# A change to a kernel

A Trainium2 kernel in Tile. Each change is traced through the code before it is run; then its result is given, and at the end why.

## The inputs

From the reference program:

~~~python
D_MODEL = 1024
BATCH = 1
SEQ = 256
DEPTH = 2
D_FF = 2816
D_POOL = 256
POOL_WINDOWS = (2, 4, 8, 16)
POOL_GROUP = D_POOL // len(POOL_WINDOWS)
D_CONV = 256
CONV_WIDTH = 3
NA_HEADS = 8
NA_HEAD_DIM = 64
D_NA = NA_HEADS * NA_HEAD_DIM
D_MIX = D_POOL + D_CONV + D_NA
GRID_W = 64
NA_ROWS = 8
NA_COLS = 16
D_IN = D_POOL + 3 * D_CONV + 3 * D_NA
ALPHA = (2.0 * DEPTH) ** 0.25
BETA = (8.0 * DEPTH) ** -0.25
LN_EPS = 1e-5
NEG_INF = -1e30
N_MEM = 256
N_BRANCH = 3
NORM_EPS = 1e-6
MLA_HEADS = 8
MLA_NOPE = 64
MLA_ROPE = 32
MLA_V = 64
MLA_Q_RANK = 256
MLA_KV_RANK = 128
ROPE_THETA = 10000.0
Q_BLOCK = 128
MLA_W = MLA_HEADS * MLA_V
GLA_HEADS = 4
GLA_DK = 64
GLA_DV = 128
GLA_GATE_RANK = 16
GLA_GATE_NORM = 16.0
GLA_CHUNK = 64
GLA_W = GLA_HEADS * GLA_DV
RWKV_HEADS = 8
RWKV_N = 64
RWKV_DECAY_RANK = 64
RWKV_ICLR_RANK = 64
RWKV_GATE_RANK = 160
RWKV_GN_EPS = 64e-5
RWKV_W = RWKV_HEADS * RWKV_N
RWKV_COLS = 3 * RWKV_W + RWKV_DECAY_RANK + RWKV_ICLR_RANK + RWKV_GATE_RANK
def setup_inputs(seed=0):
    out = dict(first_inputs(seed))
    for name, value in second_inputs(seed + 1).items():
        if name != "x":
            out[name + "_2"] = value
    return out
def setup_inputs(seed=0):
    import zlib
    import numpy as np
    out = dict(_drawn_inputs(seed))
    spreads = {}
    factors = {'rpb': 8.0,
     'mla_q_norm_2': 5.692,
     'mla_kv_norm_2': 3.02,
     'rwkv_ln_b_2': 14.844,
     'gla_norm_2': 3.162,
     'rwkv_w_decay_2': 4.166,
     'rwkv_a0_2': 3.785,
     'rwkv_k_k_2': 3.687,
     'rwkv_k_a_2': 3.153,
     'rwkv_ln_w_2': 3.571}
    for name, (base, spread) in spreads.items():
        noise = np.random.default_rng([zlib.crc32(name.encode()), seed]).standard_normal(out[name].shape)
        drawn = base * np.exp(spread * noise) if base else spread * noise
        out[name] = __import__('jax').numpy.asarray(drawn.astype(out[name].dtype))
    for name, factor in factors.items():
        out[name] = (out[name] * factor).astype(out[name].dtype)
    return out
~~~

## The kernel

This version passes the check below. Parts that the changes do not touch are left out, as marked.

~~~python
import itertools
import math
from contextlib import ExitStack
import concourse.bass as bass
import concourse.tile as tile
from concourse import mybir
from concourse.masks import make_identity
F32 = mybir.dt.float32
F32R = mybir.dt.float32r
U8 = mybir.dt.uint8
I32 = mybir.dt.int32
AF = mybir.ActivationFunctionType
ALU = mybir.AluOpType
AX = mybir.AxisListType
P = 128
S = 256
D = 1024
L = 2
FF = 2816
NFC = 11
ALPHA = (2.0 * L) ** 0.25
POOL_WINDOWS = (2, 4, 8, 16)
NA_SLOTS = (0, 2, 1, 3, 4, 6, 5, 7)
# ... lines 24 to 30 stand in the diff
GN_EPS = 64e-5
DECAY = math.exp(-0.5)
TWO_PI = 2.0 * math.pi
GLA_LEVELS = (64, 32, 16, 8, 4, 2, 1)
class Split:
    def __init__(self, pool, tag, nk):
        self.hi = []
        self.lo = []
        for k in range(0, nk, 4):
            n = min(4, nk - k)
            self.hi.append(pool.tile([P, n, S], F32R, tag=tag, name="sp_hi"))
            self.lo.append(pool.tile([P, n, S], F32R, tag=tag, name="sp_lo"))
    def h(self, k, c=slice(0, S)):
        return self.hi[k // 4][:, k % 4, c]
    def l(self, k, c=slice(0, S)):
        return self.lo[k // 4][:, k % 4, c]
def tok(t):
    return slice(t * P, (t + 1) * P)
class Gen:
    def __init__(self, ctx, tc, A, out):
        self.tc = tc
        self.nc = tc.nc
        self.A = A
        self.out = out
        self.phase = lambda n, bufs, side="left": tc.tile_pool(name=n, bufs=bufs, side=side, reuse_waits="tile")
        pool = lambda n, **k: ctx.enter_context(tc.tile_pool(name=n, **k))
        self.const = pool("const", bufs=1)
        self.raw = pool("raw", bufs=4)
        self.wgt = pool("wgt", bufs=5)
# ... lines 60 to 66 left out
        self.ident = self.const.tile([P, P], F32, tag="ident", name="ident")
# ... lines 68 to 78 left out
    def ring(self, key, banks):
        self.rings[key] = itertools.cycle(banks)
# ... lines 81 to 84 left out
    def bank(self, key="mm", name="acc"):
        i = next(self.rings[key])
        return self.psum.tile([P, 512], F32, tag=f"b{i}", name=name)
    def trbank(self, name="tr"):
        return self.bank("tr", name)
    def pg(self, shape, dt=F32, name="pg"):
        return self.page.tile(shape, dt, tag="pg", name=name)
    def small(self, n, name="s"):
        return self.sm.tile([P, n], F32, tag=f"s{n}", name=name, bufs=6)
    def load(self, src, lo=True):
        nc = self.nc
        n = src.shape[-1]
        w = self.raw.tile([P, n], F32, tag="raw", name="w_raw")
        nc.sync.dma_start(out=w, in_=src)
        wh = self.wgt.tile([P, n], F32R, tag="wh", name="w_hi")
        nc.scalar.activation(out=wh, in_=w, func=AF.Copy)
        if not lo:
            return wh, None
        wl = self.wgt.tile([P, n], F32R, tag="wl", name="w_lo")
        nc.vector.tensor_tensor(out=wl, in0=w, in1=wh, op=ALU.subtract)
        return wh, wl
    def mm3(self, out, ah, al, bh, bl, start, stop):
        mm = self.nc.tensor.matmul
        mm(out, lhsT=ah, rhs=bh, start=start, stop=False)
        mm(out, lhsT=ah, rhs=bl, start=False, stop=False)
        mm(out, lhsT=al, rhs=bh, start=False, stop=stop)
    def split_from(self, ps, hi, lo):
        self.nc.scalar.activation(out=hi, in_=ps, func=AF.Copy)
        self.nc.vector.tensor_tensor(out=lo, in0=ps, in1=hi, op=ALU.subtract)
# ... lines 114 to 141 left out
        acc = [[None, None], [None, None]]
# ... lines 143 to 194 left out
            def h(k, c):
                return hs[k // 2][:, 0, k % 2, c]
            @staticmethod
            def l(k, c):
                return hs[k // 2][:, 1, k % 2, c]
        self.rowsplit_gemm(H, lambda k: dn[k * P : (k + 1) * P, :], 2 * NFC, post)
    def ln_post(self, c, eps, g, b, xs, g2=None):
# ... lines 202 to 232 left out
    def block1(self, layers=L, stages=3 * L, chain=True):
        A = self.A
        nc = self.nc
        xs = Split(self.px, "px", 8)
# ... lines 237 to 285 left out
        acc = [self.bank(), self.bank()]
# ... lines 287 to 298 left out
    def mixer1(self, l, xs):
        A = self.A
# ... lines 301 to 309 left out
        kT = self.pg([P, 4, S], name="kT")
        def keep(dst):
            def f(m0, acc):
                nc.scalar.copy(out=dst[:, m0 : m0 + 2], in_=acc.rearrange("p (i s) -> p i s", i=2))
            return f
# ... lines 315 to 363 left out
                    pT = self.sm.tile([P, 4, P], F32, tag="hf", name="pT", bufs=HF)
# ... lines 365 to 374 left out
            o = self.sm.tile([P, 512], F32, tag="hf", name="o", bufs=HF)
# ... lines 376 to 385 left out
        acc = self.bank()
# ... lines 387 to 405 left out
        gbT = self.sm.tile([P, 2, S], F32, tag="hf", name="gbT", bufs=HF)
        nc.scalar.copy(out=gbT, in_=gb.rearrange("p (m s) -> p m s", m=2))
# ... lines 408 to 410 left out
        rc = self.sm.tile([P, 2, S], F32, tag="hf", name="rc", bufs=HF)
        nc.sync.dma_start(out=rc, in_=A["pool_rc"])
        bd = self.sm.tile([P, 2, P], F32, tag="hf", name="bd", bufs=HF)
        nc.sync.dma_start(out=bd, in_=A["pool_bd"][l])
        pT = self.sm.tile([P, 2, S], F32, tag="hf", name="poolT", bufs=HF)
# ... lines 416 to 452 left out
        yc = self.sm.tile([P, 2, S], F32, tag="hf", name="ycT", bufs=HF)
# ... lines 454 to 465 left out
    def setup2(self):
        nc = self.nc
        A = self.A
        c = self.const.tile([P, CF_N], F32, tag="cf", name="cf")
        nc.scalar.dma_start(out=c, in_=A["cf"])
        self.cf = lambda n: c[:, CF[n][0] : CF[n][0] + CF[n][1]]
        u = self.const.tile([P, CU_N], U8, tag="cu", name="cu")
        ur = self.raw.tile([P, CU_N], F32, tag="raw", name="cu_raw")
# ... lines 474 to 492 left out
        c2 = 507.0 / 2.0**18
# ... lines 494 to 502 left out
        self.cs = self.const.tile([P, S], F32, tag="cs", name="cs")
        v.tensor_scalar(out=self.cs, in0=a, scalar1=self.cf("sign"), scalar2=None, op0=ALU.mult)
        v.memset(self.cs[0:64, :], 1.0)
    def hf(self, shape, dt=F32, name="hf"):
        return self.sm.tile(shape, dt, tag="hf", name=name, bufs=HF)
    def sumsq(self, src, acc, scale=1.0):
        n = src.shape[-1]
        j = self.hf([P, n], name="sq")
        self.nc.scalar.activation(out=j, in_=src, func=AF.Square, scale=scale, accum_out=acc)
    def pow_half(self, v, n, mul, add, name="rstd"):
        nc = self.nc
        a = self.small(n, "ve")
        nc.vector.tensor_scalar(out=a, in0=v, scalar1=mul, scalar2=add, op0=ALU.mult, op1=ALU.add)
        r = self.small(n, name)
        nc.gpsimd.tensor_tensor(out=r, in0=a, in1=self.mhalf[:, :n], op=ALU.pow)
        return r
# ... lines 519 to 530 left out
    def rms_post(self, scale, res, g, g2, xs, spill=None):
# ... lines 532 to 557 left out
    def block2(self, layers=L, stages=4 * L, xs=None):
        A = self.A
        nc = self.nc
        tc = self.tc
        done = 0
# ... lines 563 to 571 left out
                    spill = [self.dr.tile([P, D], F32, tag=f"xs{t}", name="xs") for t in range(2)]
# ... lines 573 to 605 left out
    def ws(self, out, w, base, width, m, xs, nk):
        per = w[0][0].shape[-1] // width
        for k in range(nk):
            wh, wl = w[k // per]
            o = (k % per) * width + base
            self.mm3(out, wh[:, o : o + m], wl[:, o : o + m], xs.h(k), xs.l(k), k == 0, k == nk - 1)
    def shift(self, z, acc, mu, omu):
        nc = self.nc
        nc.scalar.activation(out=z, in_=acc, func=AF.Copy, scale=omu)
        nc.vector.scalar_tensor_tensor(
            out=z[:, 1:S], in0=acc[:, 0 : S - 1], scalar=mu, in1=z[:, 1:S], op0=ALU.mult, op1=ALU.add
        )
# ... lines 618 to 620 left out
        live = [[start, gen, prio, None] for gen, prio, start in threads]
# ... lines 622 to 644 left out
    def done(self, name):
        self.fresh.append(name)
    def mixer2(self, l, xs, ph):
# ... lines 648 to 655 stand in the diff
        rp = inner.enter_context(self.phase("rp", 1, "right"))
        self.mt = lambda shape, tag, bufs=1, dt=F32, name=None: mp.tile(shape, dt, tag=tag, name=name or tag, bufs=bufs)
        self.wk = lambda shape, name, dt=F32: mp.tile(shape, dt, tag="wk", name=name, bufs=WK)
# ... lines 659 to 664 stand in the diff
        self.run([
# ... lines 666 to 683 left out
    def rw_prep(self):
        A = self.A
        nc = self.nc
        V, SC, PE = nc.vector, nc.scalar, nc.tensor
        rt, l, xs, cf = self.rt, self.l, self.xs2, self.cf
        rv = self.rv = rt([P, 31], "rv")
        nc.scalar.dma_start(out=rv, in_=A["rv"][l])
        omu = rt([P, 15], "omu")
        V.tensor_scalar(out=omu, in0=rv[:, 0:15], scalar1=-1.0, scalar2=1.0, op0=ALU.mult, op1=ALU.add)
        ha = rt([P, 8], "ha")
        V.tensor_scalar(out=ha[:, 0:4], in0=rv[:, 15:19], scalar1=0.5, scalar2=None, op0=ALU.mult)
# ... lines 695 to 771 stand in the diff
            V.scalar_tensor_tensor(
                out=ll, in0=c3(th), scalar=1.0, in1=lh.bitcast(F32), op0=ALU.add, op1=ALU.subtract
            )
            yield 2.5
            acc = self.bank("rp")
            for c in range(2):
                PE.matmul(acc[:, c * S : (c + 1) * S], lhsT=lh[:, c], rhs=self.tri, start=True, stop=False)
                PE.matmul(acc[:, c * S : (c + 1) * S], lhsT=ll[:, c], rhs=self.tri, start=False, stop=True)
# ... lines 780 to 786 stand in the diff
            V.tensor_tensor(out=f[:, 1:2], in0=f[:, 0:1], in1=AR[:, 0, 1, P - 1 : P], op=ALU.mult)
# ... lines 788 to 798 stand in the diff
            BK = rt([P, 2, 2, P], "BK", 2)
            V.tensor_tensor(out=BK[:, :, 0], in0=c3(b1), in1=EI, op=ALU.mult)
# ... lines 801 to 831 left out
        def finish(j):
            yield f"rc{j}"
            Y, Vn, bon = self.Y.pop(j)
            rw = W.pop(j)
            G = self.bank("rp")
            for t in range(2):
                g = G[:, t * P : (t + 1) * P]
                PE.matmul(g, lhsT=sg0[:, tok(t)], rhs=rw[:, 2, :], start=True, stop=False)
                PE.matmul(g, lhsT=sg1[32:64, tok(t)], rhs=rw[32:64, 1, :], start=False, stop=True)
            st = rt([P, 4, 6], "st")
            mv = rt([P, 4, 2], "mv")
            for i in range(4):
                V.bn_stats(out=st[:, i], in_=Y[:, i * 64 : (i + 1) * 64])
            for i in range(4):
                V.bn_aggr(out=mv[:, i], in_=st[:, i])
            ve = rt([P, 4], "ve")
            V.tensor_scalar(out=ve, in0=mv[:, :, 1], scalar1=GN_EPS, scalar2=None, op0=ALU.add)
# ... lines 849 to 886 left out
    def rw_chain(self):
        nc = self.nc
        V, SC, PE = nc.vector, nc.scalar, nc.tensor
        rt, cf, cu = self.rt, self.cf, self.cu
        X = XT = None
        for j in range(4):
            yield f"rp{j}"
            AR, BK, Vn, Bn, bon, f = self.pairs.pop(j)
            MT = self.MT
            for c in range(2):
                for e in range(2):
# ... lines 898 to 905 left out
                    V.copy_predicated(
# ... lines 907 to 953 stand in the diff
            for c in range(2):
                rb, ub = acc[:, 3 * P * c : 3 * P * c + P], acc[:, P : 2 * P]
                if c:
                    PE.matmul(rb, lhsT=AR[:, 1, 0, :], rhs=Sb, start=True, stop=False)
                for e in range(2):
                    h = slice(e * 64, e * 64 + 64)
                    PE.matmul(rb[:, h], lhsT=MT[e][:, c, 2, :], rhs=Vn[:, c, h], start=c == 0, stop=c == 0 or e == 1)
                rh = rt([P, P], "rh")
# ... lines 962 to 968 stand in the diff
                if c:
                    PE.matmul(yc, lhsT=AR[:, 1, 1, :], rhs=Sb, start=True, stop=False)
                for e in range(2):
                    h = slice(c * P + e * 64, c * P + e * 64 + 64)
                    hv = slice(e * 64, e * 64 + 64)
# ... lines 974 to 990 left out
    def attn2(self):
        yield from self.mla()
        yield from self.gla()
    def mla(self):
        A = self.A
# ... lines 996 to 1032 stand in the diff
            kq = self.wk([P, 2, 2, S], "mla_kq")
            wh, wl = self.load(A["mla_kq"][l, g])
            nc.gpsimd.tensor_copy(kq[64:128, 0], self.krot[64:128, :].unsqueeze(1).to_broadcast([64, 2, S]))
# ... lines 1036 to 1055 left out
            for t in range(2):
# ... lines 1057 to 1075 left out
                rs = self.small(2, "rs2")
                V.reciprocal(rs, sm)
                res.append((s, rs))
# ... lines 1079 to 1109 stand in the diff
            self.split_from(tr[:, 0:S], oa.h(g), oa.l(g))
            yield 1.0
# ... lines 1112 to 1118 left out
        self.oa = oa
        self.done("oa")
        yield 0.5
    def gla(self):
        A = self.A
        nc = self.nc
# ... lines 1125 to 1147 stand in the diff
        V.scalar_tensor_tensor(out=e, in0=zs, scalar=-1.0, in1=zs, op0=ALU.mult, op1=ALU.min)
        SC.activation(out=e, in_=e, func=AF.Exp)
        SC.activation(out=e, in_=e, func=AF.Ln, bias=1.0)
        V.scalar_tensor_tensor(out=e, in0=zs, scalar=0.0, in1=e, op0=ALU.min, op1=ALU.subtract)
# ... lines 1152 to 1156 left out
        for dst, o, n in ((R, 0, 1024), (R1, 1024, 512)):
            raw = self.raw.tile([P, n], F32, tag="raw", name="gla_raw")
# ... lines 1159 to 1162 left out
        V.tensor_tensor(out=qk, in0=gqT, in1=kT, op=ALU.mult)
        acc = self.bank()
        for t in range(2):
            for j in range(2):
                PE.matmul(
                    acc[:, 4 * t + 2 * j : 4 * t + 2 * j + 2], lhsT=qk[:, j, tok(t)], rhs=cf("sel2"), start=True, stop=True
                )
        dk = self.small(8, "dk")
# ... lines 1171 to 1177 stand in the diff
            for half in range(2):
                rhs = R[:, 0:512] if half == 0 else (R[:, 512:1024] if t == 0 else R1)
                acc = self.bank()
                lc = slice(j * P, (j + 1) * P)
                PE.matmul(acc, lhsT=lah[:, t, lc], rhs=rhs, start=True, stop=False)
                PE.matmul(acc, lhsT=lal[:, t, lc], rhs=rhs, start=False, stop=True)
                SC.activation(
                    out=E[:, 4 * half : 4 * half + 4], in_=acc.rearrange("p (a t) -> p a t", a=4), func=AF.Exp,
                    scale=1.0 / 16.0,
# ... lines 1187 to 1227 left out
        for t in range(2):
# ... lines 1229 to 1258 left out
            if t == 0:
                yield "boa"
                ob = self.oT()
            self.transpose_split(o, ob, 0, t, 4)
            yield 6.0
        self.ob = ob
        self.done("ob")
        yield 0.5
    def fill2(self):
        A = self.A
# ... lines 1269 to 1316 stand in the diff
        acc = [self.bank("ff"), self.bank("ff")]
        for u, src in enumerate(units):
            wh, wl = self.load(src)
            for t in range(2):
                for kk in range(kpu):
                    k = u * kpu + kk
                    s = slice(kk * width, (kk + 1) * width)
                    self.mm3(
                        acc[t][:, :width], xs.h(k, tok(t)), xs.l(k, tok(t)), wh[:, s], wl[:, s], k == 0, k == 7
                    )
            yield DTF
        for t in range(2):
            consume(t, acc[t])
    def branch(self, i, n, os):
        nc = self.nc
        c = slice(n * 512, (n + 1) * 512)
        acc = [self.bank("ff"), self.bank("ff")]
        for u in range(2):
            wh, wl = self.load(self.A["w_branch"][self.l, i, n, u])
            for t in range(2):
                for kk in range(2):
                    k = 2 * u + kk
                    s = slice(kk * 512, (kk + 1) * 512)
                    self.mm3(acc[t], os.h(k, tok(t)), os.l(k, tok(t)), wh[:, s], wl[:, s], k == 0, k == 3)
            yield DTF
        for t in range(2):
            m = self.merged[t][:, c]
# ... lines 1344 to 1350 stand in the diff
        A = self.A
        nc = self.nc
        tc = self.tc
        V, SC, PE = nc.vector, nc.scalar, nc.tensor
# ... lines 1355 to 1367 left out
        kT = [mp.tile([P, 4, S], F32, tag="kT", name="kT", bufs=2) for _ in range(2)]
        qT = [mp.tile([P, 4, S], F32, tag="qT", name="qT", bufs=2) for _ in range(2)]
        vn = [mp.tile([P, D], F32, tag="vn", name="vn", bufs=2) for _ in range(2)]
        def keep(dst):
            def f(m0, acc):
                SC.copy(out=dst[:, m0 : m0 + 2], in_=acc.rearrange("p (i s) -> p i s", i=2))
            return f
# ... lines 1375 to 1378 left out
        pT = [mp.tile([P, 4, S], F32, tag="pT", name="pT", bufs=2) for _ in range(2)]
# ... lines 1380 to 1415 left out
        os = Split_of(op, "oT", 8, 4)
# ... lines 1417 to 1447 left out
def pack_chunks(w, width=512):
    import numpy as np
    *lead, k, n = w.shape
    kpu = 1024 // width
    a = w.reshape(*lead, k // (P * kpu), kpu, P, n // width, width)
    nl = len(lead)
    a = a.transpose(*range(nl), nl + 3, nl + 0, nl + 2, nl + 1, nl + 4)
    return np.ascontiguousarray(a).reshape(*lead, n // width, k // (P * kpu), P, kpu * width)
def layouts(inp):
# ... lines 1457 to 1475 left out
    cs = np.clip(c - 8, 0, 64 - 16)
# ... lines 1477 to 1504 left out
    o["ffn_out2"] = inp["w_ffn_out_2"]
    sizes = (256, 128, 32, 256, 256, 512, 512, 16, 512, 512, 512, 64, 64, 160, 3072)
    cq, ckv, kr, gq, gk, gv, gg, ga, zr, zk, zv, xw, xa, xg, gl = np.split(inp["w_in_2"], np.cumsum(sizes)[:-1], axis=2)
    zero16 = np.zeros((L, D, 16), f)
# ... lines 1509 to 1515 stand in the diff
    o["winE"] = pack_units(np.concatenate([gq[..., 128:], gk], axis=2), 384, 2)[:, 0]
    o["winF"] = pack_chunks(gg)[:, 0]
    o["winG"] = pack_chunks(gl)
    g = np.concatenate([inp["mla_q_norm_2"], inp["mla_kv_norm_2"]], axis=1)
    o["mla_g"] = g
    q = inp["mla_w_uq_2"].reshape(L, 256, 8, 96)
    q = np.concatenate([q, q[..., 80:96], q[..., 64:80]], axis=3).reshape(L, 256, 1024)
    q = pack_units(q, 256, 2)[:, :, 0]
    kv = inp["mla_w_ukv_2"].reshape(L, 128, 8, 128)
# ... lines 1525 to 1531 stand in the diff
    col = lambda a: a.reshape(L, -1, P).transpose(0, 2, 1)
    rv[:, :, 0:12] = col(mu[:, :1536])
    rv[:, :, 12] = mu[:, 1536:1664]
    rv[:, :, 13] = mu[:, 1664:1792]
    rv[:, 32:64, 14] = mu[:, 1792:1824]
    for i, n in enumerate(("a0", "k_k", "k_a", "r_k")):
        rv[:, :, 15 + 4 * i : 19 + 4 * i] = col(inp[f"rwkv_{n}_2"])
# ... lines 1539 to 1547 stand in the diff
    o["rw_ln"] = np.ascontiguousarray(ln.transpose(0, 2, 1, 3))
    wb = inp["w_branch_2"].reshape(L, 3, 512, D)
    o["w_branch"] = pack_chunks(wb)
    o["w_out2"] = inp["w_out_2"]
# ... lines 1552 to 1576 left out
    dup = np.zeros((P, 64))
# ... lines 1578 to 1585 left out
    lev = []
# ... lines 1587 to 1631 left out
        xs = g.block1()
        g.block2(xs=xs)
# ... lines 1634 to 1636 left out
~~~

## The check

Each version is built for the chip and then run in the instruction-level simulator with its race detector on. The run must end, and the outputs must be finite and agree with the reference within bounds. A version can fail by a data race, a semaphore race, a deadlock, NaN or inf, wrong values, a read of memory that it has not written, or a refusal by the build. The simulator fills memory that was never written with NaN and refuses most reads of bytes that still belong to an earlier tile. Tile gives a tile its slot at its first write; tiles of one tag take their slots in the order in which the code first writes them, while other ready work may be reordered; a deadlock over slots is found when the kernel is built.

## Change 1, to the kernel above

~~~diff
--- before.py
+++ after.py
@@ -24,7 +24,7 @@
 SKEW = 3
 HF = 6
 WK = 7
-DTF = 6.0
+DTF = 4.0
 T0F = 0.0
 PR = (300, 200, 100, 0)
 NORM_EPS = 1e-6
@@ -648,8 +648,8 @@
         nc = self.nc
         self.ring("ch", (4, 5))
         self.ring("rp", (2,))
-        self.ring("ff", (3, 6))
-        self.ring("mm", (0, 1, 7))
+        self.ring("ff", (3, 6, 7))
+        self.ring("mm", (0, 1))
         self.rings["tr"] = self.rings["mm"]
         inner = ExitStack()
         mp = ph.enter_context(self.phase("mp", 1, "right"))
@@ -659,6 +659,9 @@
         self.rt = lambda shape, tag, bufs=1, dt=F32: rp.tile(shape, dt, tag=tag, name=tag, bufs=bufs)
         self.l = l
         self.xs2 = xs
+        self.pairs = {}
+        self.Y = {}
+        self.z = {}
         self.merged = [self.mt([P, D], "merged", 2) for _ in range(2)]
         self.oc = Split_of(mp, "oc", 4, 2)
         self.oT = lambda: Split_of(mp, "oT", 4, 2)
@@ -695,77 +698,38 @@
         V.tensor_scalar(out=ha[:, 4:8], in0=rv[:, 23:27], scalar1=0.5, scalar2=None, op0=ALU.mult)
         cka = rt([P, 4], "cka")
         V.tensor_scalar(out=cka, in0=rv[:, 23:27], scalar1=-0.5, scalar2=1.0, op0=ALU.mult, op1=ALU.add)
-        wC = [self.load(A["winC"][l, u]) for u in range(4)]
-        acc = self.bank("rp")
-        self.ws(acc[:, 0:S], wC, 0, 512, P, xs, 8)
-        self.ws(acc[:, S : 2 * S], wC, 128, 512, P, xs, 8)
-        zwa = rt([P, S], "zwa")
-        self.shift(zwa, acc[:, 0:S], rv[:, 12:13], omu[:, 12:13])
-        sg0 = rt([P, S], "sg0")
-        self.shift(sg0, acc[:, S : 2 * S], rv[:, 13:14], omu[:, 13:14])
-        twx = rt([65, S], "twx")
-        V.memset(twx[64:65, :], 1.0)
-        SC.activation(out=twx[0:64, :], in_=zwa[0:64, :], func=AF.Tanh)
-        yield 8.0
-        acc = self.bank("ch")
-        misc = acc[:, 0:S]
-        self.ws(misc, wC, 256, 512, P, xs, 8)
-        self.ws(acc[:, S : 2 * S], wC, 384, 512, P, xs, 8)
-        af = self.af = self.mt([64, S], "af")
-        V.memset(af[0:32, :], 1.0)
-        SC.copy(out=af[0:16, :], in_=misc[0:16, :])
-        kz = self.hf([P, S], name="kz")
-        V.tensor_tensor(out=kz[64:128, :], in0=misc[64:128, :], in1=self.cs[64:128, :], op=ALU.mult)
-        sg1 = af
-        self.shift(sg1[32:64, :], misc[32:64, :], rv[32:64, 14:15], omu[32:64, 14:15])
-        self.gqT = self.mt([P, 2, S], "gqT")
-        SC.activation(out=self.gqT[:, 0], in_=acc[:, S : 2 * S], func=AF.Copy, scale=0.125)
-        kb = self.bank("ch")
-        PE.matmul(kb[64:128, 0:S], lhsT=cf("dup")[64:128, :], rhs=kz[64:128, :], start=True, stop=True)
-        self.krot = self.mt([P, S], "krot")
-        SC.copy(out=self.krot[64:128, :], in_=kb[64:128, 0:S])
+        self.omu = omu
+        self.done("rv")
+        yield 0.1
+        yield "vec"
+        zwa, sg0, sg1 = self.zwa, self.sg0, self.af
+        SC.activation(out=zwa[0:64, :], in_=zwa[0:64, :], func=AF.Tanh)
         for s in (sg0, sg1[32:64, :]):
             SC.activation(out=s, in_=s, func=AF.Tanh, scale=0.5)
             V.tensor_scalar(out=s, in0=s, scalar1=1.0, scalar2=None, op0=ALU.add)
-        self.done("misc")
-        yield 8.0
         MT = self.MT = [rt([P, 2, 4, P], f"MT{e}") for e in range(2)]
         for e in range(2):
             nc.gpsimd.memset(MT[e], 0.0)
-        self.pairs = {}
-        self.Y = {}
         tmp = lambda name: rt([P, S], "tmp", 6)
         c3 = lambda a: a.rearrange("p (c t) -> p c t", c=2)
         KS = -0.5 * DECAY
         W = {}
         def prep(j):
-            w = [self.load(A["winD"][l, j, u]) for u in range(4)]
             rw = W[j] = rt([P, 3, P], "rw", 2)
             nc.scalar.dma_start(out=rw, in_=A["rw_w"][l, j])
-            z = []
-            acc = self.bank("rp")
-            for i in range(2):
-                a = acc[:, i * S : (i + 1) * S]
-                self.ws(a, w, i * P, 384, P, xs, 8)
-                zt = rt([P, S], "z", 3)
-                self.shift(zt, a, rv[:, 4 * i + j : 4 * i + j + 1], omu[:, 4 * i + j : 4 * i + j + 1])
-                z.append(zt)
-                yield 3.0
-            zr, zk = z
+            yield f"z{j}"
+            zr, zk, zv = self.z.pop(j)
             kk = tmp("kk")
             V.tensor_scalar(out=kk, in0=zk, scalar1=rv[:, 19 + j : 20 + j], scalar2=None, op0=ALU.mult)
             sq = tmp("sq")
             V.tensor_tensor(out=sq, in0=kk, in1=kk, op=ALU.mult)
             acc = self.bank("rp")
             for t in range(2):
-                PE.matmul(
-                    acc[:, t * P : (t + 1) * P], lhsT=twx[0:65, tok(t)], rhs=rw[0:65, 0, :], start=True, stop=True
-                )
-            PE.matmul(acc[:, S : 2 * S], lhsT=rw[64:128, 1, :], rhs=zwa[64:128, :], start=True, stop=True)
+                o = acc[:, t * P : (t + 1) * P]
+                PE.matmul(o, lhsT=zwa[0:64, tok(t)], rhs=rw[0:64, 0, :], start=True, stop=False)
+                PE.matmul(o, lhsT=self.af[0:1, tok(t)], rhs=rw[0:1, 1, :], start=False, stop=True)
             th = tmp("th")
             SC.activation(out=th, in_=acc[:, 0:S], func=AF.Tanh, scale=0.5)
-            tha = tmp("tha")
-            SC.activation(out=tha, in_=acc[:, S : 2 * S], func=AF.Tanh, scale=0.5, bias=ha[:, j : j + 1])
             lh = rt([P, 2, P], "tmp", 6, dt=F32R)
             ll = rt([P, 2, P], "tmp", 6, dt=F32R)
             SC.activation(out=lh, in_=c3(th), func=AF.Copy, bias=1.0)
@@ -780,7 +744,7 @@
             a4 = acc.rearrange("p (c k t) -> p c k t", c=2, k=2)
             AR = rt([P, 2, 2, P], "AR", 2)
             SC.activation(out=AR, in_=a4, func=AF.Exp, scale=KS)
-            EI = rt([P, 2, P], "EI")
+            EI = tmp("EI").rearrange("p (c t) -> p c t", c=2)
             SC.activation(out=EI, in_=a4[:, :, 1, :], func=AF.Exp, scale=-KS)
             f = rt([P, 2], "f", 2)
             V.reciprocal(f[:, 0:1], AR[:, 1, 0, 0:1])
@@ -788,11 +752,11 @@
             yield 2.5
             acc = self.bank("rp")
             PE.matmul(acc[:, 0:S], lhsT=cf("blk2"), rhs=sq, start=True, stop=True)
-            self.ws(acc[:, S : 2 * S], w, 2 * P, 384, P, xs, 8)
+            PE.matmul(acc[:, S : 2 * S], lhsT=rw[64:128, 1, :], rhs=zwa[64:128, :], start=True, stop=True)
+            tha = tmp("tha")
+            SC.activation(out=tha, in_=acc[:, S : 2 * S], func=AF.Tanh, scale=0.5, bias=ha[:, j : j + 1])
             V.tensor_scalar(out=sq, in0=acc[:, 0:S], scalar1=2e-24, scalar2=None, op0=ALU.max)
             V.reciprocal(sq, sq)
-            zv = rt([P, S], "z", 3)
-            self.shift(zv, acc[:, S : 2 * S], rv[:, 8 + j : 9 + j], omu[:, 8 + j : 9 + j])
             b1 = tmp("b1")
             V.scalar_tensor_tensor(out=b1, in0=tha, scalar=1.0, in1=kk, op0=ALU.add, op1=ALU.mult)
             V.tensor_tensor(out=b1, in0=b1, in1=sq, op=ALU.mult)
@@ -907,47 +871,41 @@
                         MT[e][:, c], cu("rw").rearrange("p (k t) -> p k t", k=4), b.rearrange("p (k t) -> p k t", k=4)
                     )
                 yield 2.0
-            X = [rt([P, 2, P], f"X{e}") for e in range(2)]
-            XT = [rt([P, 2, P], f"XT{e}") for e in range(2)]
-            b = [self.bank("ch"), self.bank("ch")]
-            bc = lambda a, n: a.unsqueeze(1).to_broadcast([P, 2, n])
-            c2 = lambda a: a.rearrange("p (c t) -> p c t", c=2)
+            X = rt([P, 4, P], "X")
+            XT = rt([P, 4, P], "XT")
+            bw = self.bank("ch")
+            bt = self.bank("ch")
+            m4 = lambda a: a.rearrange("p (m t) -> p m t", m=4)
+            bc = lambda a, n: a.unsqueeze(1).to_broadcast([P, 4, n])
             for e in range(2):
-                V.tensor_tensor(out=XT[e], in0=MT[e][:, :, 0, :], in1=bc(cf("low1"), P), op=ALU.mult)
-                V.tensor_tensor(out=XT[e], in0=bc(self.ident, P), in1=XT[e], op=ALU.subtract)
-                for c in range(2):
-                    PE.transpose(b[e][:, S + c * P : S + (c + 1) * P], XT[e][:, c], self.ident)
-                SC.copy(out=X[e], in_=c2(b[e][:, S : 2 * S]))
-            yield 1.5
+                xe = XT[:, 2 * e : 2 * e + 2]
+                V.tensor_tensor(out=xe, in0=MT[e][:, :, 0, :], in1=bc(cf("low1"), P)[:, 0:2], op=ALU.mult)
+            V.tensor_tensor(out=XT, in0=bc(self.ident, P), in1=XT, op=ALU.subtract)
+            for m in range(4):
+                PE.transpose(bt[:, m * P : (m + 1) * P], XT[:, m], self.ident)
+            SC.copy(out=X, in_=m4(bt))
+            yield 2.5
             for i, s in enumerate((2, 4, 8, 16, 32, 64)):
                 right = lambda a: a.rearrange("p (n two s) -> p n two s", two=2, s=s)[:, :, 1, :]
-                Ym = []
-                for e in range(2):
-                    for c in range(2):
-                        PE.matmul(
-                            b[e][:, c * 64 : c * 64 + 64], lhsT=MT[e][:, c, 0, :], rhs=right(X[e][:, c]),
-                            start=True, stop=True,
-                        )
-                    y = rt([P, 2, 64], f"Ym{e}")
-                    V.tensor_tensor(
-                        out=y, in0=c2(b[e][:, 0:P]), in1=bc(cf("lev")[:, 64 * i : 64 * i + 64], 64), op=ALU.mult
-                    )
-                    Ym.append(y)
-                    if i:
-                        for c in range(2):
-                            PE.transpose(b[e][:, S + c * P : S + (c + 1) * P], X[e][:, c], self.ident)
-                        SC.copy(out=XT[e], in_=c2(b[e][:, S : 2 * S]))
-                for e in range(2):
-                    for c in range(2):
-                        PE.matmul(
-                            b[e][:, P + c * 64 : P + c * 64 + 64], lhsT=XT[e][:, c, :], rhs=Ym[e][:, c, :],
-                            start=True, stop=True,
-                        )
-                    xr = right(X[e].rearrange("p c t -> p (c t)"))
-                    V.tensor_tensor(
-                        out=xr, in0=xr, in1=b[e][:, P : 2 * P].rearrange("p (n s) -> p n s", s=s), op=ALU.subtract
-                    )
-                yield 2.5
+                for m in range(4):
+                    PE.matmul(
+                        bw[:, m * 64 : m * 64 + 64], lhsT=MT[m // 2][:, m % 2, 0, :], rhs=right(X[:, m]),
+                        start=True, stop=True,
+                    )
+                if i:
+                    for m in range(4):
+                        PE.transpose(bt[:, m * P : (m + 1) * P], X[:, m], self.ident)
+                Ym = rt([P, 4, 64], "Ym")
+                V.tensor_tensor(out=Ym, in0=m4(bw[:, 0:S]), in1=bc(cf("lev")[:, 64 * i : 64 * i + 64], 64), op=ALU.mult)
+                if i:
+                    SC.copy(out=XT, in_=m4(bt))
+                for m in range(4):
+                    PE.matmul(bw[:, S + m * 64 : S + m * 64 + 64], lhsT=XT[:, m], rhs=Ym[:, m], start=True, stop=True)
+                xr = right(X.rearrange("p m t -> p (m t)"))
+                V.tensor_tensor(
+                    out=xr, in0=xr, in1=bw[:, S : 2 * S].rearrange("p (n s) -> p n s", s=s), op=ALU.subtract
+                )
+                yield 3.0
             Y = self.bank("ch", "Y")
             acc = self.bank("ch")
             Sb = None
@@ -962,7 +920,7 @@
                 SC.copy(out=rh, in_=rb)
                 for e in range(2):
                     h = slice(e * 64, e * 64 + 64)
-                    PE.matmul(ub[:, h], lhsT=X[e][:, c, :], rhs=rh[:, h], start=True, stop=True)
+                    PE.matmul(ub[:, h], lhsT=X[:, 2 * e + c], rhs=rh[:, h], start=True, stop=True)
                 nu = rt([P, P], "nu")
                 SC.activation(out=nu, in_=ub, func=AF.Copy, scale=-1.0)
                 yc = Y[:, c * P : (c + 1) * P]
@@ -996,37 +954,14 @@
         nc = self.nc
         V, SC, PE = nc.vector, nc.scalar, nc.tensor
         cf, l, xs = self.cf, self.l, self.xs2
-        cn = [self.wk([P, 3, S], "cn", F32R) for _ in range(2)]
-        gq = self.hf([P, 384], name="gq")
-        nc.scalar.dma_start(out=gq, in_=A["mla_g"][l : l + 1, :].partition_broadcast(P))
-        wB = [self.load(A["winB"][l, u]) for u in range(4)]
-        for t in range(2):
-            acc = self.bank()
-            for k in range(8):
-                wh, wl = wB[k // 2]
-                s = slice((k % 2) * 384, (k % 2) * 384 + 384)
-                self.mm3(acc[:, :384], xs.h(k, tok(t)), xs.l(k, tok(t)), wh[:, s], wl[:, s], k == 0, k == 7)
-            ss = self.small(2, "ss2")
-            self.sumsq(acc[:, 0:256], ss[:, 0:1], 1.0 / 16.0)
-            self.sumsq(acc[:, 256:384], ss[:, 1:2], 128.0**-0.5)
-            r = self.pow_half(ss, 2, 1.0, NORM_EPS)
-            cq = self.hf([P, 384], name="cq")
-            for i, s in enumerate((slice(0, 256), slice(256, 384))):
-                V.scalar_tensor_tensor(
-                    out=cq[:, s], in0=acc[:, s], scalar=r[:, i : i + 1], in1=gq[:, s], op0=ALU.mult, op1=ALU.mult
-                )
-            tr = self.trbank()
-            for i in range(3):
-                PE.transpose(tr[:, i * P : (i + 1) * P], cq[:, i * P : (i + 1) * P], self.ident)
-            self.split_from(tr[:, 0:384].rearrange("p (n f) -> p n f", n=3), cn[0][:, :, tok(t)], cn[1][:, :, tok(t)])
-            yield 8.0
+        yield "cn"
+        cn = self.cn
         wv, wvl = self.load(A["mla_v"][l])
         vn = self.wk([P, 2, 512], "mla_v")
         for t in range(2):
             acc = self.bank()
             self.mm3(acc, cn[0][:, 2, tok(t)], cn[1][:, 2, tok(t)], wv, wvl, True, True)
             SC.copy(out=vn[:, t], in_=acc)
-        yield "misc"
         oa = self.oT()
         sc = 96.0**-0.5
         def scores(g):
@@ -1079,31 +1014,36 @@
                 yield 2.0
             return res
         def values(g, res):
-            ob = self.bank()
-            o = self.hf([P, 2, P], name="mla_o")
+            pT = []
             for t in range(2):
-                s, rs = res[t]
                 nt = t + 1
                 tr = self.trbank()
                 for h in range(2):
                     for k in range(nt):
                         PE.transpose(
-                            tr[:, (h * nt + k) * P : (h * nt + k + 1) * P], s[:, h, k * P : (k + 1) * P], self.ident
+                            tr[:, (h * nt + k) * P : (h * nt + k + 1) * P], res[t][0][:, h, k * P : (k + 1) * P],
+                            self.ident,
                         )
-                pT = self.hf([P, 2 * nt, P], name="mla_pT")
-                SC.copy(out=pT, in_=tr[:, 0 : 2 * nt * P].rearrange("p (a q) -> p a q", a=2 * nt))
+                p = self.hf([P, 2 * nt, P], name="mla_pT")
+                SC.copy(out=p, in_=tr[:, 0 : 2 * nt * P].rearrange("p (a q) -> p a q", a=2 * nt))
+                pT.append(p)
+            yield 2.0
+            ob = self.bank()
+            o = self.hf([P, 2, P], name="mla_o")
+            for t in range(2):
+                nt = t + 1
                 for h in range(2):
                     for k in range(nt):
                         PE.matmul(
-                            ob[:, t * P + h * 64 : t * P + h * 64 + 64], lhsT=pT[:, h * nt + k],
+                            ob[:, t * P + h * 64 : t * P + h * 64 + 64], lhsT=pT[t][:, h * nt + k],
                             rhs=vn[:, k, (2 * g + h) * 64 : (2 * g + h) * 64 + 64], start=k == 0, stop=k == nt - 1,
                         )
                 V.tensor_tensor(
                     out=o[:, t].rearrange("p (h d) -> p h d", h=2),
                     in0=ob[:, t * P : (t + 1) * P].rearrange("p (h d) -> p h d", h=2),
-                    in1=rs.unsqueeze(2).to_broadcast([P, 2, 64]), op=ALU.mult,
-                )
-                yield 2.5
+                    in1=res[t][1].unsqueeze(2).to_broadcast([P, 2, 64]), op=ALU.mult,
+                )
+            yield 2.5
             tr = self.trbank()
             for t in range(2):
                 PE.transpose(tr[:, t * P : (t + 1) * P], o[:, t], self.ident)
@@ -1125,23 +1065,13 @@
         V, SC, PE = nc.vector, nc.scalar, nc.tensor
         cf, cu, l, xs = self.cf, self.cu, self.l, self.xs2
         gqT, af = self.gqT, self.af
-        w = [self.load(A["winE"][l, u]) for u in range(4)]
-        acc = self.bank()
-        for m in range(2):
-            self.ws(acc[:, m * S : (m + 1) * S], w, m * P, 384, P, xs, 8)
-        SC.activation(out=gqT[:, 1], in_=acc[:, 0:S], func=AF.Copy, scale=0.125)
-        kT = self.mt([P, 2, S], "gkT")
-        SC.copy(out=kT[:, 0], in_=acc[:, S : 2 * S])
-        yield 6.0
-        acc = self.bank()
-        self.ws(acc[:, 0:S], w, 2 * P, 384, P, xs, 8)
-        SC.copy(out=kT[:, 1], in_=acc[:, 0:S])
-        yield 4.0
-        wal = self.hf([17, 256], name="wal")
+        yield "gk"
+        kT = self.gkT
+        wal = self.hf([32, 256], name="wal")
         nc.scalar.dma_start(out=wal, in_=A["wal"][l])
         acc = self.bank()
         for t in range(2):
-            PE.matmul(acc[:, t * 256 : (t + 1) * 256], lhsT=af[0:17, tok(t)], rhs=wal, start=True, stop=True)
+            PE.matmul(acc[:, t * 256 : (t + 1) * 256], lhsT=af[0:32, tok(t)], rhs=wal, start=True, stop=True)
         zs = self.hf([P, 512], name="zs")
         SC.copy(out=zs, in_=acc)
         e = self.hf([P, 512], name="eabs")
@@ -1171,7 +1101,7 @@
         SC.copy(out=dk, in_=acc[:, 0:8])
         yield "glav"
         vn, Gt = self.gv, self.gG
-        k128 = self.mt([P, 2, P], "k128")
+        k128 = self.mt([P, 2, P], "krot", name="k128")
         U = {}
         def decays(t, j):
             E = self.wk([P, 8, P], "gla_E")
@@ -1269,48 +1199,137 @@
         nc = self.nc
         V, SC = nc.vector, nc.scalar
         l, xs = self.l, self.xs2
-        gn = self.mt([P, P], "gn")
-        nc.scalar.dma_start(out=gn, in_=A["gla_n"][l : l + 1, :].partition_broadcast(P))
+        yield "rv"
+        rv, omu, rt, cf = self.rv, self.omu, self.rt, self.cf
+        def low_rank():
+            wC = [self.load(A["winC"][l, u]) for u in range(4)]
+            acc = self.bank("ff")
+            self.ws(acc[:, 0:S], wC, 0, 512, P, xs, 8)
+            self.ws(acc[:, S : 2 * S], wC, 128, 512, P, xs, 8)
+            self.zwa = rt([P, S], "zwa")
+            self.shift(self.zwa, acc[:, 0:S], rv[:, 12:13], omu[:, 12:13])
+            self.sg0 = rt([P, S], "sg0")
+            self.shift(self.sg0, acc[:, S : 2 * S], rv[:, 13:14], omu[:, 13:14])
+            yield 2 * DTF
+            acc = self.bank("ff")
+            misc = acc[:, 0:S]
+            self.ws(misc, wC, 256, 512, P, xs, 8)
+            self.ws(acc[:, S : 2 * S], wC, 384, 512, P, xs, 8)
+            af = self.af = self.mt([64, S], "af")
+            SC.copy(out=af[0:32, :], in_=misc[0:32, :])
+            V.memset(af[0:1, :], 1.0)
+            self.shift(af[32:64, :], misc[32:64, :], rv[32:64, 14:15], omu[32:64, 14:15])
+            self.done("vec")
+            kz = self.hf([P, S], name="kz")
+            V.tensor_tensor(out=kz[64:128, :], in0=misc[64:128, :], in1=self.cs[64:128, :], op=ALU.mult)
+            self.gqT = self.mt([P, 2, S], "gqT")
+            SC.activation(out=self.gqT[:, 0], in_=acc[:, S : 2 * S], func=AF.Copy, scale=0.125)
+            yield 2 * DTF
+            kb = self.bank("mm")
+            nc.tensor.matmul(kb[64:128, 0:S], lhsT=cf("dup")[64:128, :], rhs=kz[64:128, :], start=True, stop=True)
+            self.krot = self.mt([P, S], "krot")
+            SC.copy(out=self.krot[64:128, :], in_=kb[64:128, 0:S])
+        def recur(j):
+            w = [self.load(A["winD"][l, j, u]) for u in range(4)]
+            z = self.z[j] = []
+            for i in range(3):
+                if i != 1:
+                    acc = self.bank("ff")
+                a = acc[:, (i % 2) * S : (i % 2 + 1) * S]
+                self.ws(a, w, i * P, 384, P, xs, 8)
+                zt = rt([P, S], "z", 6)
+                self.shift(zt, a, rv[:, 4 * i + j : 4 * i + j + 1], omu[:, 4 * i + j : 4 * i + j + 1])
+                z.append(zt)
+                if i == 2:
+                    self.done(f"z{j}")
+                yield DTF
+        def latent():
+            cn = self.cn = [self.wk([P, 3, S], "cn", F32R) for _ in range(2)]
+            gq = self.hf([P, 384], name="gq")
+            nc.scalar.dma_start(out=gq, in_=A["mla_g"][l : l + 1, :].partition_broadcast(P))
+            def keep(t, acc):
+                ss = self.small(2, "ss2")
+                self.sumsq(acc[:, 0:256], ss[:, 0:1], 1.0 / 16.0)
+                self.sumsq(acc[:, 256:384], ss[:, 1:2], 128.0**-0.5)
+                r = self.pow_half(ss, 2, 1.0, NORM_EPS)
+                cq = self.hf([P, 384], name="cq")
+                for i, s in enumerate((slice(0, 256), slice(256, 384))):
+                    V.scalar_tensor_tensor(
+                        out=cq[:, s], in0=acc[:, s], scalar=r[:, i : i + 1], in1=gq[:, s], op0=ALU.mult, op1=ALU.mult
+                    )
+                tr = self.trbank()
+                for i in range(3):
+                    nc.tensor.transpose(tr[:, i * P : (i + 1) * P], cq[:, i * P : (i + 1) * P], self.ident)
+                self.split_from(
+                    tr[:, 0:384].rearrange("p (n f) -> p n f", n=3), cn[0][:, :, tok(t)], cn[1][:, :, tok(t)]
+                )
+                if t:
+                    self.done("cn")
+            yield from self.nat_steps(xs, [A["winB"][l, u] for u in range(4)], 384, keep)
+        def gla_qk():
+            w = [self.load(A["winE"][l, u]) for u in range(4)]
+            kT = self.gkT = self.mt([P, 2, S], "gkT")
+            acc = self.bank("ff")
+            for m in range(2):
+                self.ws(acc[:, m * S : (m + 1) * S], w, m * P, 384, P, xs, 8)
+            SC.activation(out=self.gqT[:, 1], in_=acc[:, 0:S], func=AF.Copy, scale=0.125)
+            SC.copy(out=kT[:, 0], in_=acc[:, S : 2 * S])
+            yield 2 * DTF
+            acc = self.bank("ff")
+            self.ws(acc[:, 0:S], w, 2 * P, 384, P, xs, 8)
+            SC.copy(out=kT[:, 1], in_=acc[:, 0:S])
+            self.done("gk")
+            yield DTF
         def gate(i, dst):
             for n in range(2):
                 yield from self.nat_steps(
                     xs, [A["winG"][l, 2 * i + n, u] for u in range(4)], 512,
-                    lambda t, a: SC.activation(out=dst[t][:, n * 512 : (n + 1) * 512], in_=a, func=AF.Tanh, scale=0.5),
-                )
-        yield from gate(0, self.merged)
-        vn = self.wk([P, 2, 512], "gla_v")
-        yield from self.nat_steps(
-            xs, [A["winA"][l, u] for u in range(4)], 512, lambda t, a: SC.copy(out=vn[:, t], in_=a)
-        )
-        Gt = self.wk([P, 2, 512], "gla_g")
-        def keep_g(t, a):
-            th = self.mt([P, 512], "gth", 4)
-            SC.activation(out=th, in_=a, func=AF.Tanh, scale=0.5)
-            V.scalar_tensor_tensor(out=th, in0=th, scalar=1.0, in1=a, op0=ALU.add, op1=ALU.mult)
-            V.tensor_tensor(
-                out=Gt[:, t].rearrange("p (h v) -> p h v", h=4), in0=th.rearrange("p (h v) -> p h v", h=4),
-                in1=gn.unsqueeze(1).to_broadcast([P, 4, P]), op=ALU.mult,
+                    lambda t, a: SC.activation(out=dst(t, n), in_=a, func=AF.Tanh, scale=0.5),
+                )
+        def gla_v():
+            vn = self.gv = self.wk([P, 2, 512], "gla_v")
+            yield from self.nat_steps(
+                xs, [A["winA"][l, u] for u in range(4)], 512, lambda t, a: SC.copy(out=vn[:, t], in_=a)
             )
-        yield from self.nat_steps(xs, [A["winF"][l, u] for u in range(4)], 512, keep_g)
-        self.gv, self.gG = vn, Gt
-        self.done("glav")
-        for i in (1, 2):
-            self.gth = []
+        def gla_g():
+            Gt = self.gG = self.wk([P, 2, 512], "gla_g")
+            gn = self.hf([P, P], name="gn")
+            nc.scalar.dma_start(out=gn, in_=A["gla_n"][l : l + 1, :].partition_broadcast(P))
+            def keep(t, a):
+                th = self.mt([P, 512], "gth", 4)
+                SC.activation(out=th, in_=a, func=AF.Tanh, scale=0.5)
+                V.scalar_tensor_tensor(out=th, in0=th, scalar=1.0, in1=a, op0=ALU.add, op1=ALU.mult)
+                V.tensor_tensor(
+                    out=Gt[:, t].rearrange("p (h v) -> p h v", h=4), in0=th.rearrange("p (h v) -> p h v", h=4),
+                    in1=gn.unsqueeze(1).to_broadcast([P, 4, P]), op=ALU.mult,
+                )
+            yield from self.nat_steps(xs, [A["winF"][l, u] for u in range(4)], 512, keep)
+            self.done("glav")
+        def gates(i):
+            self.gth = {(t, n): self.mt([P, 512], "gth", 4) for n in range(2) for t in range(2)}
+            yield from gate(i, lambda t, n: self.gth[t, n])
+        def product(i, os):
             for n in range(2):
-                th = [self.mt([P, 512], "gth", 4) for _ in range(2)]
-                self.gth.append(th)
-                yield from self.nat_steps(
-                    xs, [A["winG"][l, 2 * i + n, u] for u in range(4)], 512,
-                    lambda t, a: SC.activation(out=th[t], in_=a, func=AF.Tanh, scale=0.5),
-                )
-            if i == 1:
-                yield "oa"
-                for n in range(2):
-                    yield from self.branch(0, n, self.oa)
-                self.done("boa")
-                yield "ob"
-                for n in range(2):
-                    yield from self.branch(1, n, self.ob)
+                yield from self.branch(i, n, os())
+        yield from low_rank()
+        yield from recur(0)
+        yield from latent()
+        yield from recur(1)
+        yield from gla_v()
+        yield from gla_qk()
+        yield from gla_g()
+        yield "rp0"
+        yield from recur(2)
+        yield from gate(0, lambda t, n: self.merged[t][:, n * 512 : (n + 1) * 512])
+        yield "rp1"
+        yield from recur(3)
+        yield from gates(1)
+        yield "oa"
+        yield from product(0, lambda: self.oa)
+        self.done("boa")
+        yield "ob"
+        yield from product(1, lambda: self.ob)
+        yield from gates(2)
         yield "oc"
     def nat_steps(self, xs, units, width, consume):
         kpu = 8 // len(units)
@@ -1344,7 +1363,7 @@
             if i == 0:
                 nc.vector.scalar_tensor_tensor(out=m, in0=m, scalar=1.0, in1=acc[t], op0=ALU.add, op1=ALU.mult)
             else:
-                th = self.gth[n][t]
+                th = self.gth[t, n]
                 nc.vector.scalar_tensor_tensor(out=th, in0=th, scalar=1.0, in1=acc[t], op0=ALU.add, op1=ALU.mult)
                 nc.vector.tensor_tensor(out=m, in0=m, in1=th, op=ALU.add)
     def mem_attn(self, l, xs, ph):
@@ -1509,7 +1528,7 @@
     krs = np.concatenate([kr[..., 16:], kr[..., :16]], axis=2)
     o["winA"] = pack_chunks(gv)[:, 0]
     o["winB"] = pack_units(np.concatenate([cq, ckv], axis=2), 384, 2)[:, 0]
-    misc = [ga, zero16, xg[..., 128:], kr, krs]
+    misc = [zero16, ga, xg[..., 128:], kr, krs]
     o["winC"] = pack_chunks(np.concatenate([xw, xa, xg[..., :128], *misc, gq[..., :128]], axis=2))[:, 0]
     d = np.stack([a.reshape(L, D, 4, P) for a in (zr, zk, zv)], axis=3).reshape(L, D, 4 * 384)
     o["winD"] = pack_units(d, 384, 2)
@@ -1525,7 +1544,10 @@
     o["mla_v"] = np.ascontiguousarray(kv[..., 64:].reshape(L, 128, 512))
     kn = kv[..., :64].reshape(L, 128, 4, 128).transpose(0, 2, 1, 3)
     o["mla_kq"] = np.concatenate([kn, q], axis=3)
-    o["wal"] = np.concatenate([inp["gla_w_alpha_2"], inp["gla_b_alpha_2"][:, None]], axis=1)
+    wal = np.zeros((L, 32, 256), f)
+    wal[:, 0] = inp["gla_b_alpha_2"]
+    wal[:, 16:] = inp["gla_w_alpha_2"]
+    o["wal"] = wal
     o["gla_n"] = inp["gla_norm_2"]
     mu = inp["rwkv_mu_2"]
     rv = np.zeros((L, P, 31), f)
@@ -1539,9 +1561,9 @@
     o["rv"] = rv
     wr = np.zeros((L, 3, P, 512), f)
     wr[:, 0, :64] = inp["rwkv_w_decay_2"]
-    wr[:, 0, 64] = inp["rwkv_w0_2"]
+    wr[:, 1, 0] = inp["rwkv_w0_2"]
     wr[:, 1, 32:64] = inp["rwkv_w_gate_2"][:, 128:]
-    wr[:, 1, 64:128] = inp["rwkv_w_iclr_2"]
+    wr[:, 1, 64:] = inp["rwkv_w_iclr_2"]
     wr[:, 2] = inp["rwkv_w_gate_2"][:, :128]
     o["rw_w"] = np.ascontiguousarray(wr.reshape(L, 3, P, 4, P).transpose(0, 3, 2, 1, 4))
     ln = np.stack([inp["rwkv_ln_w_2"], inp["rwkv_ln_b_2"]], axis=1).reshape(L, 2, 4, P)
~~~

### Trace

**1. Inventory, in diff order.**
- `DTF` goes 6.0 to 4.0. It is a pacing number for yields.
- PSUM rings: `ff` becomes (3, 6, 7) and `mm`/`tr` become (0, 1).
- `pairs`, `Y`, `z` are created in `mixer2`.
- `rw_prep`: the winC and winD projections leave. It waits for `vec` and `z{j}`. `twx` goes, `w0` becomes a K=1 matmul, and `EI` moves to tag `tmp`.
- `blk2` bank: the iclr matmul replaces the zv projection.
- `rw_chain`: the per-head pairs become `X`, `XT` [P,4,P] and `Ym` [P,4,64], with banks `bw`, `bt`.
- `mla`: waits for `cn`. `values` makes both `pT` first.
- `gla`: waits for `gk`, `wal` has 32 rows, and `k128` takes tag `krot`.
- `fill2`: runs all projections from `xs`, `z` has 6 buffers, `gn` moves to `hf`, and `gth` is a dict.
- `layouts`: `misc` order, `wal`, and the `w0` place in `rw_w`.

**2. Does each event have a setter, and is there a cycle?** `rv` is set by `rw_prep` before its `yield "vec"`. `fill2` then runs `low_rank`, which sets `vec`. `recur(0)` sets `z0`, `latent` sets `cn` at `t` = 1, `recur(1)` sets `z1`, `gla_qk` sets `gk`, and `gla_g` sets `glav`. `recur(2)` waits for `rp0`, which needs `z0`. `recur(3)` waits for `rp1`, which needs `z1`. Both were produced earlier in the same thread, so nothing waits on its own successor. The only printed wait on the removed `misc` was `mla`'s, and it is deleted. The scheduler body (lines 622 to 644) is left out, so how it serves two waiters on `rp0` is not visible.

**3. Attributes read across threads.** `rw_prep` reads `self.zwa, self.sg0, self.af` after `vec`. All three are assigned before `self.done("vec")`. `gla` reads `self.gqT, self.af` before its `gk` wait, but it starts after `mla`, hence after `cn`, when `low_rank` has ended. `krot` is written at the end of `low_rank`, also before `cn`. `self.gkT` is read after `gk`. The names agree.

**4. Is the new bias path right?** New misc columns: 0..15 zero, 16..31 `ga`, 32..63 xg tail, 64..127 kr/krs. `SC.copy(out=af[0:32, :])` fills rows 0..31, then `V.memset(af[0:1, :], 1.0)` overwrites row 0, a tracked write-after-write. `wal` row 0 is the bias, rows 1..15 are zero and rows 16..31 are weights, so `af[0:32]` times `wal` equals the former sum. For decay, `wr[:, 1, 0]` holds w0, and `rw[0:1, 1, :]` against `self.af[0:1]` adds one times w0. Rows 32..63 and 64..127 of slot 1 are untouched. Both operands start at partition 0. All rows read were written.

**5. Accumulation flags in that bank.** For `t` = 0: start=True, then start=False, group finished. `t` = 1's start clears the bank's bits, as the Trainium skill's PSUM page describes, but `t` = 0 needs no further add. In `recur`, `i` = 0 finishes columns 0..255 before `i` = 1 starts 256..511 in the same bank, and `i` = 2 takes a new bank. The sums stay whole.

**6. In-place tanh on `zwa`.** Only rows 0..63 change. The iclr matmul reads `zwa[64:128]`, still the shifted value, with `rw[64:128, 1, :]`, both at partition 64. `tha` is made before `b1` reads it. No printed line between its old place and its new one needs it.

**7. `tmp` slots with `EI`.** Order: kk, sq, th, lh, ll, EI fills six. `tha` is the seventh; th dies at `ll`, and lh and ll die at the tri matmuls, so three slots free up. With `b1`, kk, sq, EI, tha and b1 are live: five. Lines 801 to 831 are left out, so later temporaries cannot be counted. kk and sq have already been used by `b1`.

**8. The four-wide inverse.** Index m = 2e + c. `XT[:, 2 * e : 2 * e + 2]` is filled from `MT[e]`, the matmul uses `MT[m // 2][:, m % 2]`, and the consumer reads `X[:, 2 * e + c]`. At `i` = 0, s = 2: `right(X[:, m])` has 32 blocks of 2, 64 columns, into `bw` 0..255. XT is already the transpose, so skipping it is correct. At s = 16: 4 blocks of 16 per m, and flattened X gives 16 blocks of 16, matching 256 columns in m order. At s = 64: one block per m, four in all. The transposes fill 4 × 128 = 512 fp32 columns, exactly one bank. The update of X follows transposes that read X, and the next trip reads updated X; both are tile dependencies. Each vector instruction has at most one PSUM input.

**9. `ch` banks.** Printed order is bw, bt, Y, acc over ring (4,5): Y takes bw's bank and acc takes bt's. The last reads of `bw` and `bt` are inside the loop before, so both retire. The removed `c2` lambda is used in no printed line of the chain. Lines 974 to 990 are left out.

**10. Can two `mm` banks deadlock?** A bank's tile must be able to reach its last access before the tile two allocations later is first written. In `values`, the old `ob` spanned both `tr` banks. Now tr0 is copied, tr1 is copied, `ob` is written and fully read, then the last `tr` is taken, so nothing printed is held over a yield. `latent`'s `trbank` and `kb` are consumed by their next reads, while `mla` still waits. Score and GLA bodies are partly left out, so their holds cannot be counted.

**11. `ff`, weights and z.** `nat_steps` holds two of three `ff` banks; `recur` holds one, then the next. `fill2` holds four of the five `wh`/`wl` slots and `mla` loads one at a time: five at most. z0 and z1 fill six slots; `recur(2)` allocates only after `rp0`, when `z.pop(0)` and the printed reads have been issued.

**12. Reused and moved tiles.** `k128` is [P,2,P], 256 fp32, as is `krot`. All krot reads are in `mla`, earlier in the same thread. `gth`: `gla_g` uses two and finishes with them, `gates(1)` creates four, written in dict order (0,0), (1,0), (0,1), (1,1), and `gates(2)` comes after `product(1)` has read them. `branch` uses `self.gth[t, n]`, the same key order. `values` holds two `pT` in `hf`, but each `s` dies at its transposes, giving room for `o`. `gn` adds one `hf` tile during `gla_g`.

**13. Space.** Per partition: z +3 KiB, twx −1, EI −1, gn −0.5, k128 −1. X, XT and Ym are equal in bytes. The net is −0.5 KiB.

**14. Weighing.** No printed line yields a certain fault. The largest remaining risk is a slot cycle from the shorter `mm` ring or the extra `hf` tile, met at build; then a leftover name in an unseen line. The riskiest new access is `self.af[0:1]`, closed by `V.memset(af[0:1, :], 1.0)` before `self.done("vec")`. The forecast is a pass, with deadlock the chief alternative.

Verdict before the run: it passes the check (chance of passing: 73 in 100).

### Result

The version passed the check.

## Why change 1 passed

A near version deadlocked:

~~~text
DeadlockException: Deadlock detected!
Tile tr_10717 (needed by I-10718, InstMatmult from kernel.py::1025) is waiting for a slot of tag 'b1' of pool 'ps' (bufs=1); all of that tag's slots are held by acc_10667.
Tile acc_10782 (needed by I-10783, InstMatmult from kernel.py::108) is waiting for a slot of tag 'b0' of pool 'ps' (bufs=1); all of that tag's slots are held by tr_10761.
Tile rw_11902 (needed by I-11903, InstDMACopy from kernel.py::719) is waiting for a slot of tag 'rw' (without tag= or offset=, a tile's tag is its name) of pool 'rp' (bufs=2); all of that tag's slots are held by rw_10219, rw_11130.
[cut]
~~~

From that version to this one (the hunks that bear on the fault; 7 others are left out):

~~~diff
--- before.py
+++ after.py
@@ -1015,8 +1015,6 @@
             return res
         def values(g, res):
-            ob = self.bank()
-            o = self.hf([P, 2, P], name="mla_o")
+            pT = []
             for t in range(2):
-                s, rs = res[t]
                 nt = t + 1
                 tr = self.trbank()
@@ -1024,12 +1022,19 @@
                     for k in range(nt):
                         PE.transpose(
-                            tr[:, (h * nt + k) * P : (h * nt + k + 1) * P], s[:, h, k * P : (k + 1) * P], self.ident
+                            tr[:, (h * nt + k) * P : (h * nt + k + 1) * P], res[t][0][:, h, k * P : (k + 1) * P],
+                            self.ident,
                         )
-                pT = self.hf([P, 2 * nt, P], name="mla_pT")
-                SC.copy(out=pT, in_=tr[:, 0 : 2 * nt * P].rearrange("p (a q) -> p a q", a=2 * nt))
+                p = self.hf([P, 2 * nt, P], name="mla_pT")
+                SC.copy(out=p, in_=tr[:, 0 : 2 * nt * P].rearrange("p (a q) -> p a q", a=2 * nt))
+                pT.append(p)
+            yield 2.0
+            ob = self.bank()
+            o = self.hf([P, 2, P], name="mla_o")
+            for t in range(2):
+                nt = t + 1
                 for h in range(2):
                     for k in range(nt):
                         PE.matmul(
-                            ob[:, t * P + h * 64 : t * P + h * 64 + 64], lhsT=pT[:, h * nt + k],
+                            ob[:, t * P + h * 64 : t * P + h * 64 + 64], lhsT=pT[t][:, h * nt + k],
                             rhs=vn[:, k, (2 * g + h) * 64 : (2 * g + h) * 64 + 64], start=k == 0, stop=k == nt - 1,
                         )
@@ -1037,7 +1042,7 @@
                     out=o[:, t].rearrange("p (h d) -> p h d", h=2),
                     in0=ob[:, t * P : (t + 1) * P].rearrange("p (h d) -> p h d", h=2),
-                    in1=rs.unsqueeze(2).to_broadcast([P, 2, 64]), op=ALU.mult,
-                )
-                yield 2.5
+                    in1=res[t][1].unsqueeze(2).to_broadcast([P, 2, 64]), op=ALU.mult,
+                )
+            yield 2.5
             tr = self.trbank()
             for t in range(2):
~~~

The easiest place to break is `values`, because the change cuts `self.ring("mm", (0, 1, 7))` to `(0, 1)` and `tr` shares that ring. Each bank tag has one slot (`bufs=1`).

The near version took `ob = self.bank()` first, then one `tr` per `t`. With two banks, `ob` takes one, the first `tr` the other, and the second `tr` comes back to the bank of `ob`. That bank frees only after the `t` = 1 matmuls into `ob`. Those matmuls need the `pT` copied from the second `tr`. The result is a cycle. The message shows it: `tr_10717` waits for `b1`, held by `acc_10667`, which is likely `ob`. The waits of `acc_10782` and `rw_11902` are likely downstream.

The passing version fills both `pT` first, and only after `pT.append(p)` and `yield 2.0` does it run `ob = self.bank()`. Each `tr` is then freed by its own `SC.copy`, and the last `tr` can follow the second bank's release. Before the change, the third bank gave `ob` and both `tr` tiles separate tags, and the last `tr` came after the multiply had read `ob`.

The deciding rule is that a one-slot tag frees only after its tile's last access. It comes from the message and the stated slot rules.

On a chip. No chip run of this version is shown, and a pass in the simulator leaves that open.

The trace in hindsight. The forecast was right. Step 10 decided it: it noted that the old `ob` spanned both `tr` banks and that the new order does not hold it. The recounts hold: -0.5 KiB net in step 13, 32 blocks of 2 at s = 2 and 16 flattened blocks of 16 at s = 16 in step 8, and six `z` slots in step 11. The pass settles, for the simulator only, the doubts left on unseen lines in step 2 (scheduler), step 7 (later `tmp` tiles), step 9 (the chain's end) and step 10 (score and GLA holds). Step 14 named a slot cycle from the shorter `mm` ring or the extra `hf` tile as the largest risk; the first of these is the near version's fault.

To carry over. When a PSUM ring shared by accumulators and transposes is shortened, list the allocations made while each accumulator is still to be written. If, once the accumulator has taken its bank's only slot with its first write, the ring comes round to that bank for a tile that feeds that same accumulator, the build deadlocks.
